# A change to a kernel

A Trainium2 kernel in Tile. Each change is traced through the code before it is run; then its result is given, and at the end why.

## The inputs

From the reference program:

~~~python
D_MODEL = 1024
BATCH = 1
SEQ = 1024
DEPTH = 1
DEC_BATCH = 8
DEC_SEQ = 8
PAST_LEN = 1024
PAGE_SIZE = 128
GLA_HEADS = 4
GLA_DK = 64
GLA_DV = D_MODEL // 2 // GLA_HEADS
GLA_RANK = 16
GLA_TEMP = 16.0
GLA_CHUNK = 64
SWA_HEADS = 8
SWA_HD = D_MODEL // 2 // SWA_HEADS
DILATED_PATTERNS = ((128, 1), (512, 4), (2048, 16))
WIN_MAX = 2048
MIX_WIDTH = GLA_HEADS * GLA_DV + SWA_HEADS * SWA_HD
D_FF = -(-8 * D_MODEL // (3 * 256)) * 256
EPS = 1e-6
PROJ_SIZES = (GLA_HEADS * GLA_DK, GLA_HEADS * GLA_DK, GLA_HEADS * GLA_DV, GLA_HEADS * GLA_DV,
              GLA_RANK, SWA_HEADS * SWA_HD, SWA_HEADS * SWA_HD, SWA_HEADS * SWA_HD)
PROJ_WIDTH = sum(PROJ_SIZES)
SPLIT_IDX = tuple(int(c) for c in np.cumsum(PROJ_SIZES)[:-1])
kernel_name = 'hymba_gla_dilated_swa_decode_step'
F32 = jnp.float32
_drawn_inputs = setup_inputs
def setup_inputs(seed: int = 0) -> dict:
    key = jax.random.key(seed)
    ks = jax.random.split(key, 20)
    def nrm(k, shape, scale):
        return jax.random.normal(k, shape, F32) * scale
    wb = min(WIN_MAX, PAST_LEN)
    return {
        'x_prompt': nrm(ks[0], (BATCH, SEQ, D_MODEL), 1.0),
        'x_sample': nrm(ks[1], (DEC_BATCH, DEC_SEQ, D_MODEL), 1.0),
        'state_gla': nrm(ks[2], (DEPTH, DEC_BATCH, GLA_HEADS, GLA_DK, GLA_DV), 1.0),
        'cache_swa_k': nrm(ks[3], (DEPTH, DEC_BATCH, wb, SWA_HEADS, SWA_HD), 1.0),
        'cache_swa_v': nrm(ks[4], (DEPTH, DEC_BATCH, wb, SWA_HEADS, SWA_HD), 1.0),
        'w_in': nrm(ks[5], (DEPTH, D_MODEL, PROJ_WIDTH), D_MODEL ** -0.5),
        'w_gate_up': nrm(ks[6], (DEPTH, GLA_RANK, GLA_HEADS * GLA_DK), GLA_RANK ** -0.5),
        'b_gate': nrm(ks[7], (DEPTH, GLA_HEADS * GLA_DK), 0.1),
        'g_mix_norm': 1.0 + nrm(ks[8], (DEPTH, D_MODEL), 0.02),
        'g_gla_norm': 1.0 + nrm(ks[9], (DEPTH, GLA_HEADS * GLA_DV), 0.02),
        'w_out': nrm(ks[10], (DEPTH, MIX_WIDTH, D_MODEL), MIX_WIDTH ** -0.5),
        'g_ffn_norm': 1.0 + nrm(ks[11], (DEPTH, D_MODEL), 0.02),
        'w_ffn_gate': nrm(ks[12], (DEPTH, D_MODEL, D_FF), D_MODEL ** -0.5),
        'w_ffn_up': nrm(ks[13], (DEPTH, D_MODEL, D_FF), D_MODEL ** -0.5),
        'w_ffn_down': nrm(ks[14], (DEPTH, D_FF, D_MODEL), D_FF ** -0.5),
        'g_final': 1.0 + nrm(ks[15], (D_MODEL,), 0.02),
    }
def setup_inputs(seed=0):
    import zlib
    import numpy as np
    out = dict(_drawn_inputs(seed))
    spreads = {}
    factors = {'g_gla_norm': 6.848, 'g_ffn_norm': 4.161, 'g_final': 2.859}
    for name, (base, spread) in spreads.items():
        noise = np.random.default_rng([zlib.crc32(name.encode()), seed]).standard_normal(out[name].shape)
        drawn = base * np.exp(spread * noise) if base else spread * noise
        out[name] = __import__('jax').numpy.asarray(drawn.astype(out[name].dtype))
    for name, factor in factors.items():
        out[name] = (out[name] * factor).astype(out[name].dtype)
    return out
~~~

## The kernel

This version passes the check below. Parts that the changes do not touch are left out, as marked.

~~~python
import math
from contextlib import ExitStack
import numpy as np
import concourse.bass as bass
import concourse.tile as tile
from concourse import mybir
from concourse.masks import make_identity
from concourse._compat import with_exitstack
F32 = mybir.dt.float32
F32R = mybir.dt.float32r
U32 = mybir.dt.uint32
I32 = mybir.dt.int32
AF = mybir.ActivationFunctionType
ALU = mybir.AluOpType
PSUM = bass.MemoryType.PSUM
P = 128
D = 1024
KT = D // P
T = 1024
NB = 8
NQ = 8
TS = NB * NQ
TT = T + TS
NTT = T // P
DFF = 2816
NF = DFF // P
EPS = 1e-6
CHUNKS = ((0, 384), (384, 384), (768, 320))
COL_QG, COL_KG, COL_VG, COL_R, COL_LR = 0, 256, 512, 1024, 1536
COL_QS, COL_KS, COL_VS = 1552, 2064, 2576
# ... lines 31 to 36 stand in the diff
GLA_TO = (72, 132)
GLA_W = (1.0, 1.75, 0.75, 1.0)
FILL_ALL = 312
LOW = 3000
def host_constants():
    slopes = 2.0 ** -(np.arange(8) + 1.0)
    def weight(delta, slope):
        count = (
            ((delta >= 0) & (delta <= 128)).astype(int)
# ... lines 46 to 49 left out
    row = np.arange(P)[:, None]
    res, u = row // 32, row % 32
# ... lines 52 to 54 left out
    for slope in slopes:
        w = weight(far, slope)
        w[:, 192:] = NEG
        bias_p.append(np.concatenate([w, weight(near, slope)], axis=1))
    bias_p = np.stack(bias_p)
    row = np.arange(P)
    r, b2, hh, q = row // 32, (row // 16) % 2, (row // 8) % 2, row % 8
    col = np.arange(768)
    idx = np.where(col < 512, 512 + col, 16 * ((col - 512) // 8) + (col - 512) % 8)
    tok = np.arange(TS)[None, :]
    parts = []
    for pair in range(4):
        slope = slopes[2 * pair + hh][:, None]
# ... lines 68 to 70 left out
        parts.append(np.concatenate([cache, new], axis=1))
# ... lines 72 to 95 left out
):
    nc = tc.nc
    mm = nc.tensor.matmul
    act = nc.scalar.activation
    vec = nc.vector
    pool = nc.gpsimd
    dma = nc.sync.dma_start
    xin = x_prompt.rearrange("a t d -> (a t) d")
    xsm = x_sample.rearrange("b t d -> (b t) d")
    yp = y_prompt.rearrange("a t d -> (a t) d")
    ys = y_sample.rearrange("b t d -> (b t) d")
    w_in, w_out, w_fg, w_fu, w_fd = w_in[0], w_out[0], w_fg[0], w_fu[0], w_fd[0]
    def open_pool(name, **kw):
        return tc.alloc_tile_pool(name=name, bufs=1, reuse_waits="tile", **kw)
    dram = open_pool("scratch", space=bass.MemoryType.DRAM)
    o_dram = dram.tile([D, TT], F32, name="o_dram")
    x_dram = dram.tile([P, KT, TT], F32, name="x_dram")
    psum = open_pool("psum", space=PSUM)
    const = open_pool("const", side="left")
    wpool = open_pool("weights", side="left")
    xpool = open_pool("xsplit", side="right")
    def bank(tag):
        return psum.tile([P, 512], F32, tag=tag, name=f"ps_{tag}", bufs=1 if tag in "AX" else 2)
    ident = const.tile([P, P], F32, name="ident")
    make_identity(nc, ident)
    gm = const.tile([P, KT], F32, name="gm")
    gf = const.tile([P, KT], F32, name="gf")
# ... lines 123 to 126 left out
    rstd_bc = const.tile([P, TT], F32, name="rstd_bc")
    def rsqrt(y, v, t):
        yi = y.bitcast(I32)
        vec.tensor_scalar(out=yi, in0=v.bitcast(I32), scalar1=1, scalar2=None, op0=ALU.logical_shift_right)
        vec.tensor_scalar(out=yi, in0=yi, scalar1=-1.0, scalar2=float(0x5F3759DF), op0=ALU.mult, op1=ALU.add)
        for _ in range(3):
# ... lines 133 to 135 left out
    def rms(y, ss, n, t):
        vec.tensor_scalar(out=ss, in0=ss, scalar1=1.0 / n, scalar2=EPS, op0=ALU.mult, op1=ALU.add)
        rsqrt(y, ss, t)
    def broadcast_rows(ps, cols, m, spare):
        vec.tensor_scalar(out=spare, in0=ident, scalar1=0.0, scalar2=cols, op0=ALU.mult, op1=ALU.add)
        nc.tensor.transpose(out=ps, in_=spare[:m, :], identity=ident[:m, :m])
    def split(hi, lo, raw, by=None):
        a = by.tensor_copy(out=hi, in_=raw) if by else act(out=hi, in_=raw, func=AF.Copy)
        return a, vec.tensor_tensor(out=lo, in0=raw, in1=hi.bitcast(F32), op=ALU.subtract)
    def fetch_w(src, scaled=False, room=None):
        nk = src.shape[0] // P
        pl, tag = room or (wpool, "wraw")
        raw = pl.tile([P, KT, P], F32, tag=tag, name=tag, bufs=1)[:, :nk]
        dma(out=raw, in_=src.rearrange("(k p) c -> p k c", p=P))
# ... lines 150 to 152 left out
    def split_w(raw, pin=False, by=None):
        nk = raw.shape[1]
        hi = wpool.tile([P, KT, P], F32R, tag="whi", name="whi", bufs=2)[:, :nk]
        lo = wpool.tile([P, KT, P], F32R, tag="wlo", name="wlo", bufs=2)[:, :nk]
# ... lines 157 to 160 left out
    def load_w(src, scaled=False, by=None, room=None):
        with tc.high_priority():
            return split_w(fetch_w(src, scaled, room), by=by)
    def mm3(ps, w, x, first=True, last=True):
        (whi, wlo), (xhi, xlo) = w, x
        n = len(whi)
        for k in range(n):
            mm(out=ps, lhsT=whi[k], rhs=xhi[k], start=first and k == 0, stop=False)
            mm(out=ps, lhsT=whi[k], rhs=xlo[k], start=False, stop=False)
            mm(out=ps, lhsT=wlo[k], rhs=xhi[k], start=False, stop=last and k == n - 1)
    xhi = xpool.tile([P, KT, TT], F32R, name="xhi")
    xlo = xpool.tile([P, KT, TT], F32R, name="xlo")
# ... lines 173 to 184 left out
        c0, n = CHUNKS[c]
        ps = bank("mm")
# ... lines 187 to 192 left out
    def evac_to(dst, scale=None):
# ... lines 194 to 204 left out
    for tt in range(NTT + 1):
        m = min(P, TT - tt * P)
        xr = start.tile([P, D], F32, tag="xr", name="xr", bufs=NTT + 1)
        dma(out=xr[:m], in_=xin[tt * P : tt * P + P] if tt < NTT else xsm)
        xrows.append(xr)
        if tt in (0, 2):
# ... lines 211 to 216 left out
        c0, n = CHUNKS[c]
        tiles = [(tt, min(P, TT - tt * P)) for tt in range(c0 // P, -(-(c0 + n) // P))]
        for i, (tt, m) in enumerate(tiles):
# ... lines 220 to 241 left out
        c0, n = CHUNKS[c]
        for tt, m in tiles:
# ... lines 244 to 251 left out
        cols = slice(tiles[0][0], tiles[-1][0] + 1)
        rms(rstd[:, cols], ss[:, cols], D, spare[:, cols])
        ps = bank("S")
        for i, (tt, m) in enumerate(tiles):
            fill = start.tile([P, P], F32, tag="fill", name="fill", bufs=2)
            broadcast_rows(ps[:, i * P : i * P + m], rstd[:, tt : tt + 1], m, fill)
        vec.tensor_copy(out=rstd_bc[:, c0 : c0 + n], in_=ps[:, :n])
# ... lines 259 to 272 left out
    tiles = stage(0)
    first_w[0] = split_w(first_w[0], pin=True)
    stats(0, tiles)
    tiles = stage(1, between(0, 0))
    first_w[1] = split_w(first_w[1], pin=True)
    stats(1, tiles)
    tiles = stage(2, between(1, 0))
# ... lines 280 to 284 left out
    for c0, n in CHUNKS:
        ps = bank("mm")
        xs = x_views(c0, n)
# ... lines 288 to 290 left out
        vec.tensor_tensor(out=lrT[0:32, c0 : c0 + n], in0=ps[0:32, :n], in1=rstd_bc[0:32, c0 : c0 + n], op=ALU.mult)
# ... lines 292 to 295 left out
        for dst, src in ((bg, b_gate), (gg, g_gla), (gf, g_ffn)):
# ... lines 297 to 313 left out
        for c0, n in CHUNKS:
# ... lines 315 to 318 left out
        vec.tensor_scalar(out=mn, in0=z, scalar1=0.0, scalar2=None, op0=ALU.min)
        vec.scalar_tensor_tensor(out=z, in0=mn, scalar=2.0, in1=z, op0=ALU.mult, op1=ALU.subtract)
        act(out=z, in_=z, func=AF.Exp)
        act(out=z, in_=z, func=AF.Ln, bias=1.0)
        vec.tensor_tensor(out=mn, in0=mn, in1=z, op=ALU.subtract)
        b = gla.tile([P, TT], F32, tag="bT", name="bT", bufs=2)
        vec.tensor_tensor_scan(out=b, data0=reset, data1=mn, initial=0.0, op0=ALU.mult, op1=ALU.add)
        bT.append(b)
    with tc.high_priority(offset=-LOW):
# ... lines 328 to 333 left out
    vec.tensor_scalar(out=ggh, in0=gg, scalar1=0.5, scalar2=None, op0=ALU.mult)
# ... lines 335 to 341 left out
            V = [gla.tile([P, 4, 256], F32, tag="V", name="V", bufs=3) for _ in range(2)]
# ... lines 343 to 345 left out
        V, Vs = values[g]
        vs = slice(i * P, (i + 1) * P)
        vT = big("vT")
        def after():
            for t0 in range(0, NTT, 4):
                ps = bank("T")
                for j in range(4):
                    nc.tensor.transpose(out=ps[:, j * P : (j + 1) * P], in_=vT[:, (t0 + j) * P : (t0 + j + 1) * P], identity=ident)
                act(out=V[t0 // 4][:, :, vs], in_=ps.rearrange("p (t f) -> p t f", f=P), func=AF.Copy)
            ps = bank("T")
            nc.tensor.transpose(out=ps[:TS, :P], in_=vT[:, T:], identity=ident)
            act(out=Vs[:TS, vs], in_=ps[:TS, :P], func=AF.Copy)
# ... lines 358 to 382 left out
    def load_o(pl, c, half):
        c0, n = CHUNKS[c]
        hi = pl.tile([P, 4, 384], F32R, tag="ohi", name="ohi", bufs=3)
        lo = pl.tile([P, 4, 384], F32R, tag="olo", name="olo", bufs=3)
        oraw = pl.tile([P, 4, 384], F32, tag="oraw", name="oraw", bufs=2)
        dma(out=oraw[:, :, :n], in_=o_dram[512 * half : 512 * half + 512, c0 : c0 + n].rearrange("(k p) t -> p k t", p=P))
        for k in range(4):
            split(hi[:, k, :n], lo[:, k, :n], oraw[:, k, :n])
        return [hi[:, k, :n] for k in range(4)], [lo[:, k, :n] for k in range(4)]
    def load_w_out(f, half):
        def room(name):
            return wpool.tile([P, KT, P], F32 if name == "wraw" else F32R, tag=name, name=name, bufs=1 if name == "wraw" else 2).rearrange(
                "p (k j) c -> p k (j c)", j=2)
        with tc.high_priority():
            raw, hi, lo = room("wraw"), room("whi"), room("wlo")
            src = w_out[512 * half : 512 * half + 512, f * P : (f + 2) * P]
            dma(out=raw, in_=src.rearrange("(k p) c -> p k c", p=P))
            split(hi, lo, raw)
        return [[[part[:, k, j * P : j * P + P] for k in range(4)] for part in (hi, lo)] for j in range(2)]
    def stream():
        after = load_w(w_in[:, jobs[0][0] : jobs[0][0] + P], scaled=True)
        for j, (_, _, begin) in enumerate(jobs):
# ... lines 405 to 422 left out
        after = load_w_out(0, 0)
        os = [load_o(outg, c, 0) for c in range(3)]
# ... lines 425 to 429 left out
                xa = outg.tile([P, 384], F32, tag="xa", name="xa", bufs=4)[:, :n]
# ... lines 431 to 445 left out
        with tc.high_priority(offset=-LOW):
            fill(upto)
    def fill_behind(ins, upto):
        with tc.issue_after(ins.ins), tc.high_priority(offset=-LOW):
            fill(int(upto))
    def gla_heads(g, q, k, V, Vs):
# ... lines 452 to 458 left out
        W = 512
        def tmp(name, bufs=1):
# ... lines 461 to 470 left out
        for b2 in range(2):
            for i in range(2):
                src = state_gla[0, :, 2 * g + i].rearrange("(c b) k v -> b k c v", b=2)[b2]
                dma(out=S0[64 * b2 : 64 * b2 + 64, :, i, :], in_=src)
        S = None
        for part in range(3):
            lo = part * W
            n = W if part < 2 else TS
            step = P if part < 2 else NQ
            ncmb = 4 if part < 2 else 1
# ... lines 481 to 486 left out
            AT = gla.tile([P, 2 * ncmb, npart], F32, tag="AT", name="AT", bufs=1)
            pool.memset(AT, 0.0)
            def view(a, h):
                return a.rearrange("p (n two h) -> p n two h", two=2, h=h)
            room = {}
# ... lines 492 to 512 left out
            for h in levels:
# ... lines 514 to 523 left out
                else:
                    for i in range(2):
                        pv = columns(i, ncmb * h).rearrange("p (x t) -> p x t", t=h)
                        for c in range(ncmb):
                            for a in range(0, P, 2 * h):
                                ins = mm(out=pv[a : a + h, c, :],
# ... lines 530 to 532 left out
                        for a in range(0, P, 2 * h):
                            vec.tensor_copy(out=AT[a : a + h, i * ncmb : (i + 1) * ncmb, a + h : a + 2 * h], in_=pv[a : a + h])
                    tick(ins, 0)
            banded(kp, qp, len(LEVELS))
            for j in range(nj):
                act(out=AT[32 * j : 32 * j + 32, :, 32 * j : 32 * j + 32], in_=comp[32 * j : 32 * j + 32], func=AF.Copy)
            E = tmp("E")[:, :n]
            act(out=E, in_=bp, func=AF.Exp, scale=1.0 / 16.0)
            qE = tmp("qE")[:, :n]
            vec.tensor_tensor(out=qE, in0=qp, in1=E, op=ALU.mult)
            kd = tmp("kd")[:, :n]
            last = bp.rearrange("p (c t) -> p c t", t=step)[:, :, step - 1 : step].broadcast_to([P, n // step, step])
            pool.tensor_tensor(out=kd.rearrange("p (c t) -> p c t", t=step), in0=last,
                               in1=bp.rearrange("p (c t) -> p c t", t=step), op=ALU.subtract)
            act(out=kd, in_=kd, func=AF.Exp, scale=1.0 / 16.0)
            vec.tensor_tensor(out=kd, in0=kp, in1=kd, op=ALU.mult)
            kps = bank("T")
            ktok = tmp("ktok")
            for c in range(ncmb):
                nc.tensor.transpose(out=kps[:npart, c * P : c * P + P], in_=kd[:, c * P : c * P + npart], identity=ident)
            act(out=ktok[:npart, : ncmb * P], in_=kps[:npart, : ncmb * P], func=AF.Copy)
            ssg = gla.tile([P, 8], F32, tag="ssg", name="ssg", bufs=2)
# ... lines 555 to 568 stand in the diff
                    ups = bank("T")
                    for i in range(2):
                        ins = mm(out=ups[64 * i : 64 * i + 64, :P], lhsT=ktok[:, c * P + 64 * i : c * P + 64 * i + 64],
                           rhs=V[part][:, c, i * P : (i + 1) * P], start=True, stop=True)
                    Sn = gla.tile([P, P], F32, tag="S", name="S", bufs=3)
                    if S is None:
                        vec.tensor_copy(out=Sn, in_=ups[:, :P])
                    else:
                        vec.scalar_tensor_tensor(out=Sn, in0=S, scalar=E[:, c * P + P - 1 : c * P + P],
                                                 in1=ups[:, :P], op0=ALU.mult, op1=ALU.add)
                    S = Sn
                    tick(ins, 1)
                normed(otok, ssg, 8)
                for i in range(2):
                    ps = bank("T")
                    for c in range(4):
                        ins = nc.tensor.transpose(out=ps[:, c * P : (c + 1) * P], in_=otok[:, 2 * c + i, :], identity=ident)
                    act(out=oT[i][:, lo : lo + n], in_=ps, func=AF.Copy)
                tick(ins, 2)
            else:
# ... lines 589 to 591 left out
                qv = qE.rearrange("p (c b t) -> p c b t", b=2, t=NQ)
                ev = E.rearrange("p (c b t) -> p c b t", b=2, t=NQ)
                for i in range(2):
                    hs = slice(64 * i, 64 * i + 64)
                    for b2 in range(2):
                        bs = slice(64 * b2, 64 * b2 + 64)
                        vec.tensor_copy(out=qm[bs, i, :].rearrange("p (c x) -> p c x", x=80)[:, :, NQ * b2 : NQ * b2 + NQ], in_=qv[hs, :, b2, :])
                        vec.tensor_copy(out=el[bs, :, i], in_=ev[hs, :, b2, NQ - 1])
# ... lines 600 to 652 left out
    def attn_pair(p):
# ... lines 654 to 660 left out
        for w in range(0, NTT, 4):
            ws = slice(w * P, (w + 4) * P)
# ... lines 663 to 669 left out
        for i, own in enumerate(heads):
            src = qr[own, T:].rearrange("p (r b q) -> p r b q", b=2, q=NQ)
# ... lines 672 to 674 left out
        V = att.tile([P, NTT, P], F32, tag="V", name="V", bufs=2)
        for t0 in range(0, NTT, 4):
# ... lines 677 to 680 left out
                rows = V[:, t0 : t0 + 4] if src is vr else smp.tile([P, 4, P], F32, tag="raw", name="stg", bufs=6)
                act(out=rows, in_=ps.rearrange("p (t f) -> p t f", f=P), func=AF.Copy)
                dma(out=dst[:, t0 : t0 + 4, fs], in_=rows)
        ps = bank("T")
        nc.tensor.transpose(out=ps[:TS, 0:P], in_=kr[:, T:], identity=ident)
        last = nc.tensor.transpose(out=ps[:TS, P : 2 * P], in_=vr[:, T:], identity=ident)
# ... lines 687 to 689 left out
        dma(out=cks[:, fs], in_=stg)
        dma(out=cvs[:, fs], in_=vnew)
        vf = Vf[p % 2]
        rows = cv_prompt[0, 0].rearrange("(c r) h e -> c r (h e)", r=4)
# ... lines 694 to 718 left out
                sb = att.tile([P, 480], F32, tag="P", name="P", bufs=6)
                st = att.tile([P, 3], F32, tag="st", name="st", bufs=8)
# ... lines 721 to 729 left out
        def outputs(gq, Ps):
# ... lines 731 to 748 left out
            for i in range(2 if far else 0):
                ps = bank("T")
                for cb, m in far:
                    for x in range(2):
                        last = nc.tensor.transpose(out=ps[:m, (2 * cb + x) * P : (2 * cb + x + 1) * P],
# ... lines 754 to 758 left out
            for j, (kt, a, b, e) in enumerate(steps):
                for i, own in enumerate(heads):
                    last = mm(out=av[own, a:b], lhsT=V[:, kt, own], rhs=pt[i][:, e : e + (b - a) // P, :],
# ... lines 762 to 770 left out
            for x in range(2):
                xs = slice(x * P, x * P + P)
# ... lines 773 to 780 left out
        for _ in sample:
            pass
    def sample_steps(p, qbd, knew, vnew):
        fs = slice(p * P, (p + 1) * P)
        sb = smp.tile([P, 832], F32, tag="sb", name="sb", bufs=1)
        dma(out=sb, in_=bias_s[p])
        st = smp.tile([P, 4], F32, tag="st", name="st", bufs=2)
        def load(src, b2, t):
            raw = smp.tile([P, 4, P], F32, tag="raw", name="raw", bufs=6)
# ... lines 790 to 797 left out
        def keys(b2, t):
            raw = load(cache_k, b2, t)
# ... lines 800 to 810 left out
        for t in range(6):
            c0 = (t % 4) * P
# ... lines 813 to 820 left out
        vec.tensor_tensor_reduce(out=sb[:, 512:832], in0=s[:, :320], in1=sb[:, 512:832], scale=-1.0, scalar=st[:, 0:1],
                                 op0=ALU.add, op1=ALU.min, accum_out=st[:, 1:2])
        act(out=sb, in_=sb, func=AF.Exp, scale=-1.0, bias=st[:, 1:2], accum_out=st[:, 2:3])
        vec.reciprocal(out=st[:, 3:4], in_=st[:, 2:3])
        act(out=sb, in_=sb, func=AF.Copy, scale=st[:, 3:4])
        pT = smp.tile([P, 7, P], F32, tag="pT", name="pT", bufs=1)
        for t0 in (0, 4):
# ... lines 828 to 831 left out
            if t0:
                nc.tensor.transpose(out=ps[:TS, nt * P : (nt + 1) * P], in_=sb[:, 6 * P :], identity=ident)
                act(out=pT[:TS, 6, :], in_=ps[:TS, nt * P : (nt + 1) * P], func=AF.Copy)
            act(out=pT[:, t0 : t0 + nt, :], in_=ps[:, : nt * P].rearrange("p (t q) -> p t q", q=P), func=AF.Copy)
        yield
        av = bank("X")
        mm(out=av[:, :256], lhsT=pT[:TS, 6, :], rhs=vnew.unsqueeze(1).broadcast_to([TS, 2, P]), start=True, stop=False)
        for t in range(6):
            vts = [load(cache_v, b2, t) for b2 in range(2)]
            for b2 in range(2):
                for r in range(4):
                    rs = slice(32 * r, 32 * r + 32)
                    mm(out=av[rs, b2 * P : (b2 + 1) * P], lhsT=pT[:, t, rs], rhs=vts[b2][:, r, :], start=False, stop=t == 5 and b2 == 1)
            yield
        avs = smp.tile([P, 256], F32, tag="avs", name="avs", bufs=1)
        vec.tensor_copy(out=avs, in_=av[:, :256])
        ps = bank("T")
        osT = smp.tile([P, TS], F32, tag="osT", name="osT", bufs=1)
        for b2 in range(2):
            nc.tensor.transpose(out=ps[:, b2 * P : (b2 + 1) * P], in_=avs[:, b2 * P : (b2 + 1) * P], identity=ident)
            pv = ps[:, b2 * P : (b2 + 1) * P].rearrange("p (r b i q) -> p r b i q", b=2, i=2, q=NQ)
            ov = osT.rearrange("p (r b q) -> p r b q", b=2, q=NQ)
            for i in range(2):
                own = slice(64 * i, 64 * i + 64)
                vec.tensor_copy(out=ov[own, :, b2, :], in_=pv[own, :, b2, i, :])
        dma(out=o_dram[512 + p * P : 512 + (p + 1) * P, T:], in_=osT)
    for p in range(4):
        attn_pair(p)
    fill(1000)
    assert filled[0] == FILL_ALL
# ... lines 862 to 1031 stand in the diff
_OUTS = [(1, T, D), (NB, NQ, D), (1, 1, 4, 64, 128), (1, NB, 4, 64, 128),
         (1, 1, T, 8, 64), (1, 1, T, 8, 64), (1, NB, NQ, 8, 64), (1, NB, NQ, 8, 64)]
def kernel(**inputs):
    import concourse.bacc as _bacc
    from concourse.bass_utils import run_bass_kernel_spmd as _run
    nc = _bacc.Bacc("TRN2", target_bir_lowering=False, num_devices=1)
    arrays, args = {}, []
    named = [(n, np.ascontiguousarray(inputs[n])) for n in _INS] + list(host_constants().items())
    for name, a in named:
        arrays[f"in_{name}_dram"] = a
        args.append(nc.dram_tensor(f"in_{name}_dram", a.shape, mybir.dt.from_np(a.dtype), kind="ExternalInput").ap())
    for i, shape in enumerate(_OUTS):
        args.append(nc.dram_tensor(f"out_{i}_dram", shape, F32, kind="ExternalOutput").ap())
# ... lines 1045 to 1048 left out
~~~

## The check

Each version is built for the chip and then run in the instruction-level simulator with its race detector on. The run must end, and the outputs must be finite and agree with the reference within bounds. A version can fail by a data race, a semaphore race, a deadlock, NaN or inf, wrong values, a read of memory that it has not written, or a refusal by the build. The simulator fills memory that was never written with NaN and refuses most reads of bytes that still belong to an earlier tile. Tile gives a tile its slot at its first write; tiles of one tag take their slots in the order in which the code first writes them, while other ready work may be reordered; a deadlock over slots is found when the kernel is built.

## Change 1, to the kernel above

~~~diff
--- before.py
+++ after.py
@@ -31,6 +31,7 @@
 LEVELS = (16, 8, 4, 2, 1)
 NEG = -1.0e30
 BIG = 5
+NH = TT // 4
 FILL_AT = (156, 199, 242, 273, 306)
 FILL_FIRST = 6
 GLA_FROM = (28, 76)
@@ -555,14 +556,16 @@
             if part < 2:
                 otok = gla.tile([P, 8, P], F32, tag="otok", name="otok", bufs=2)
                 for c in range(ncmb):
-                    tt = part * 4 + c
+                    halves = (slice(0, 64), slice(64, 128))
+                    os_ = [bank("AX"[i])[:, :P] for i in range(2)]
                     for i in range(2):
-                        o = bank("AX"[i])[:, :P]
-                        hs = slice(64 * i, 64 * i + 64)
-                        mm(out=o, lhsT=AT[:, i * ncmb + c, :], rhs=V[part][:, c, i * P : (i + 1) * P],
-                           start=True, stop=S is None)
-                        if S is not None:
-                            mm(out=o, lhsT=qE[hs, c * P : c * P + P], rhs=S[hs, :], start=False, stop=True)
+                        for ts in halves:
+                            mm(out=os_[i][ts], lhsT=AT[:, i * ncmb + c, ts], rhs=V[part][:, c, i * P : (i + 1) * P],
+                               start=True, stop=S is None)
+                    for ts in halves if S is not None else ():
+                        for i, hs in enumerate(halves):
+                            mm(out=os_[i][ts], lhsT=qE[hs, c * P + ts.start : c * P + ts.stop], rhs=S[hs, :], start=False, stop=True)
+                    for i, o in enumerate(os_):
                         x = 2 * c + i
                         vec.tensor_copy(out=otok[:, x, :], in_=o)
                         square_sum(o, ssg[:, x : x + 1])
@@ -862,170 +865,320 @@
     smp.release()
     att.release()
     big_pool.release()
-    late = open_pool("late", side="left")
-    h = late.tile([P, KT, TT], F32, name="h")
-    ff = open_pool("hn", side="right")
-    hhi = ff.tile([P, KT, TT], F32R, name="hhi")
-    hlo = ff.tile([P, KT, TT], F32R, name="hlo")
+    late = open_pool("late", side="right")
+    bx = open_pool("bx", side="right")
+    ffp = open_pool("ffn", side="left")
     outp = open_pool("outp", side="left")
+    def residual():
+        return late.tile([P, KT, 2 * NH], F32, name="h", tag="h", bufs=1)
+    h = [residual(), None]
     ones = outp.tile([P, 1], F32, name="ones")
     vec.memset(ones, 1.0)
-    os = [load_o(outp, c, 1) for c in range(3)]
-    sq_acc = [outp.tile([P, 384], F32, tag="acc", name="acc", bufs=3) for _ in CHUNKS]
-    for f in range(KT):
-        if f % 2 == 0:
-            ws = load_w_out(f, 1)
-        for c, (c0, n) in enumerate(CHUNKS):
-            cs = slice(c0, c0 + n)
-            xa = outp.tile([P, 384], F32, tag="xa", name="xa", bufs=4)[:, :n]
-            dma(out=xa, in_=x_dram[:, f, cs])
-            ps = bank("mm")
-            mm3(ps[:, :n], ws[f % 2], os[c])
-            vec.tensor_tensor(out=h[:, f, cs], in0=ps[:, :n], in1=xa, op=ALU.add)
-            act(out=hhi[:, f, cs], in_=h[:, f, cs], func=AF.Copy, scale=gf[:, f : f + 1])
-            vec.scalar_tensor_tensor(out=hlo[:, f, cs], in0=h[:, f, cs], scalar=gf[:, f : f + 1],
-                                     in1=hhi[:, f, cs].bitcast(F32), op0=ALU.mult, op1=ALU.subtract)
-            if f == 0:
-                act(out=sq_acc[c][:, :n], in_=h[:, f, cs], func=AF.Square)
+    def load_rows(c0):
+        hi = outp.tile([P, 4, NH], F32R, tag="ohi", name="ohi", bufs=4)
+        lo = outp.tile([P, 4, NH], F32R, tag="olo", name="olo", bufs=4)
+        for k in range(0, 4, 2):
+            oraw = outp.tile([P, 2, NH], F32, tag="oraw", name="oraw", bufs=3)
+            dma(out=oraw, in_=o_dram[512 + k * P : 512 + (k + 2) * P, c0 : c0 + NH].rearrange("(k p) t -> p k t", p=P))
+            split(hi[:, k : k + 2], lo[:, k : k + 2], oraw)
+        return [hi[:, k] for k in range(4)], [lo[:, k] for k in range(4)]
+    def out_half(hf):
+        os = [load_rows(2 * NH * hf + NH * n) for n in range(2)]
+        sq_acc = outp.tile([P, 2 * NH], F32, tag="acc", name="acc", bufs=2)
+        for f in range(KT):
+            if f % 2 == 0:
+                ws = load_w_out(f, 1)
+            for n in range(2):
+                cs = slice(NH * n, NH * n + NH)
+                xs = x_dram[:, f, 2 * NH * hf + NH * n : 2 * NH * hf + NH * n + NH]
+                xa = outp.tile([P, NH], F32, tag="xa", name="xa", bufs=3)
+                dma(out=xa, in_=xs)
+                ps = bank("mm")[:, :NH]
+                mm3(ps, ws[f % 2], os[n])
+                row = xa if hf else h[0][:, f, cs]
+                vec.tensor_tensor(out=row, in0=ps, in1=xa, op=ALU.add)
+                if hf:
+                    dma(out=xs, in_=xa)
+                if f == 0:
+                    act(out=sq_acc[:, cs], in_=row, func=AF.Square)
+                else:
+                    sq = outp.tile([P, NH], F32, tag="sq", name="sq", bufs=2)
+                    act(out=sq, in_=row, func=AF.Square)
+                    pool.tensor_tensor(out=sq_acc[:, cs], in0=sq_acc[:, cs], in1=sq, op=ALU.add)
+        tiles = [(j, min(P, 2 * NH - j * P)) for j in range(-(-2 * NH // P))]
+        st = outp.tile([P, 3, len(tiles)], F32, tag="st", name="st", bufs=2)
+        vec.memset(st, 1.0)
+        ps = bank("A")
+        for j, m in tiles:
+            mm(out=ps[:m, j : j + 1], lhsT=sq_acc[:, j * P : j * P + m], rhs=ones, start=True, stop=True)
+        for j0, j1, m in ((0, len(tiles) - 1, P), (len(tiles) - 1, len(tiles), tiles[-1][1])):
+            vec.tensor_copy(out=st[:m, 0, j0:j1], in_=ps[:m, j0:j1])
+        rms(st[:, 1, :], st[:, 0, :], D, st[:, 2, :])
+        rows = outp.tile([P, len(tiles), P], F32, tag="rows", name="rows", bufs=1)
+        vec.tensor_copy(out=rows, in_=st[:, 1, :].unsqueeze(2).broadcast_to([P, len(tiles), P]))
+        rb = [bank("A"), bank("X")]
+        for j, m in tiles:
+            nc.tensor.transpose(out=rb[j // 4][:, j % 4 * P : j % 4 * P + m], in_=rows[:m, j, :], identity=ident[:m, :m])
+        t0 = 2 * NH * hf
+        vec.tensor_copy(out=rstd_bc[:, t0 : t0 + 512], in_=rb[0])
+        vec.tensor_copy(out=rstd_bc[:, t0 + 512 : t0 + 2 * NH], in_=rb[1][:, : 2 * NH - 512])
+    ORDER = (("M1", "A11", 0, "a", True), ("M6", "S2", 4, "b", True), ("M5", "S1", 3, "c", True), ("M7", "S3", 5, "b", False),
+             ("M2", "A12", 1, "a", False), ("M3", "S4", 2, "c", False), ("M4", "A22", 6, "b", False))
+    def blocks(src, w):
+        raw = {}
+        turn = [0]
+        def room(name):
+            t = raw[name] = ffp.tile([P, KT * P], F32, tag="raw", name="raw", bufs=6)[:, :w]
+            return t
+        for name, m, k in (("A11", 0, 0), ("A21", 1, 0), ("A22", 1, 1), ("A12", 0, 1)):
+            src(room(name), m, k)
+        add = lambda out, a, b, op: pool.tensor_tensor(out=out, in0=raw[a], in1=raw[b], op=op)
+        add(room("S1"), "A21", "A22", ALU.add)
+        add(raw["A21"], "A11", "A21", ALU.subtract)
+        raw["S3"] = raw["A21"]
+        def parts(name):
+            if name == "S2":
+                add(raw["A11"], "S1", "A11", ALU.subtract)
+                raw["S2"] = raw["A11"]
+            if name == "S4":
+                add(raw["A12"], "A12", "S2", ALU.subtract)
+                raw["S4"] = raw["A12"]
+            pair = []
+            for part in ("whi", "wlo"):
+                if wturn[0] % 3 < 2:
+                    t = wpool.tile([P, KT, P], F32R, tag=part, name=part, bufs=2).rearrange("p k c -> p (k c)")
+                else:
+                    t = ffp.tile([P, KT * P], F32R, tag=part, name=part, bufs=1)
+                pair.append(t[:, :w])
+            wturn[0] += 1
+            split(*pair, raw[name])
+            return pair
+        return parts
+    wturn = [0]
+    def winograd(src, w, view, x, nk, after):
+        with tc.high_priority():
+            parts = blocks(src, w)
+        banks = {"a": psum2.tile([P, 2, 512], F32, tag="a", name="ps_a", bufs=1)[:, :, :NH]}
+        for name, block, slot, bk, first in ORDER:
+            with tc.high_priority():
+                hi, lo = (view(part) for part in parts(block))
+            if bk not in banks:
+                banks[bk] = psum2.tile([P, 2, 512], F32, tag=bk, name=f"ps_{bk}", bufs=2 if bk == "b" else 1)[:, :, :NH]
+            for s in range(2):
+                for k in range(nk):
+                    xhi, xlo = x(k, slot)
+                    one = lambda l, r, i: mm(out=banks[bk][:, s], lhsT=l[:, k, s], rhs=r, start=first and k == 0 and i == 0,
+                                             stop=k == nk - 1 and i == 2, skip_group_check=not first)
+                    one(hi, xhi, 0)
+                    one(hi, xlo, 1)
+                    one(lo, xhi, 2)
+            after(name, banks)
+    def temps():
+        return [ffp.tile([P, 2, NH], F32, tag=t, name=t, bufs=b) for t, b in (("s1", 2), ("u2", 1), ("v5", 1))]
+    def new_block():
+        return ffp.tile([P, 4, NH], F32, tag="B", name="B", bufs=2)
+    def operand(pl, B, tag):
+        t = ffp.tile([P, 4, NH], F32, tag="T", name="T", bufs=1)
+        sub = lambda out, a, b: pool.tensor_tensor(out=out, in0=a, in1=b, op=ALU.subtract)
+        sub(t[:, 0], B[:, 3], B[:, 0])
+        sub(t[:, 2], B[:, 2], B[:, 3])
+        sub(t[:, 1], B[:, 2], t[:, 0])
+        sub(t[:, 3], B[:, 1], t[:, 1])
+        hi, lo = (pl.tile([P, 7, NH], F32R, tag=f"{tag}{part}", name=f"{tag}{part}", bufs=4 if tag == "x" else 3) for part in ("hi", "lo"))
+        split(hi[:, 0:3], lo[:, 0:3], B[:, 0:3])
+        split(hi[:, 3:7], lo[:, 3:7], t)
+        return hi, lo
+    def norm_half(hf):
+        t0 = 2 * NH * hf
+        xs = []
+        for k in range(0, KT, 2):
+            B = new_block()
+            for j, v in ((0, B[:, 0:4:3]), (1, B[:, 1:3])):
+                if hf:
+                    dma(out=v, in_=x_dram[:, k + j, t0 : t0 + 2 * NH].rearrange("p (n t) -> p n t", t=NH))
+                vec.scalar_tensor_tensor(
+                    out=v, in0=v if hf else h[0][:, k + j].rearrange("p (n t) -> p n t", t=NH), scalar=gf[:, k + j : k + j + 1],
+                    in1=rstd_bc[:, t0 : t0 + 2 * NH].rearrange("p (n t) -> p n t", t=NH), op0=ALU.mult, op1=ALU.mult)
+            xs.append(operand(bx, B, "x"))
+        return xs
+    def gate_up(i, xs):
+        s1, u2, v5 = temps()
+        B = new_block()
+        def src(t, m, k):
+            cols = slice((2 * i + m) * P, (2 * i + m + 1) * P)
+            t = t.rearrange("p (s k c) -> p s k c", s=2, c=P)
+            for s, wt in enumerate((w_fg, w_fu)):
+                dma(out=t[:, s], in_=wt[:, cols].rearrange("(k two p) c -> two p k c", two=2, p=P)[k])
+        def made(slot, c, eng):
+            act(out=B[:, slot], in_=c[:, 0], func=AF.Silu)
+            eng.tensor_tensor(out=B[:, slot], in0=B[:, slot], in1=c[:, 1], op=ALU.mult)
+        def after(name, ps):
+            add = lambda out, a, b: vec.tensor_tensor(out=out, in0=a, in1=ps[b], op=ALU.add)
+            if name == "M1":
+                act(out=s1, in_=ps["a"], func=AF.Copy)
+            elif name == "M6":
+                add(u2, s1, "b")
+            elif name == "M5":
+                add(v5, s1, "c")
+            elif name == "M7":
+                add(v5, v5, "b")
+                made(2, v5, pool)
+            elif name == "M2":
+                made(0, ps["a"], vec)
+            elif name == "M3":
+                add(u2, u2, "c")
+                made(3, u2, pool)
             else:
-                sq = outp.tile([P, 384], F32, tag="sq", name="sq", bufs=2)
-                act(out=sq[:, :n], in_=h[:, f, cs], func=AF.Square)
-                pool.tensor_tensor(out=sq_acc[c][:, :n], in0=sq_acc[c][:, :n], in1=sq[:, :n], op=ALU.add)
-    st = outp.tile([P, 3, NTT + 1], F32, name="st")
-    vec.memset(st, 1.0)
-    tiles = [(c, j, 3 * c + j, min(P, n - j * P)) for c, (_, n) in enumerate(CHUNKS) for j in range(-(-n // P))]
-    ps = bank("A")
-    for c, j, t, m in tiles:
-        mm(out=ps[:m, t : t + 1], lhsT=sq_acc[c][:, j * P : j * P + m], rhs=ones, start=True, stop=True)
-    vec.tensor_copy(out=st[:, 0, :NTT], in_=ps[:, :NTT])
-    vec.tensor_copy(out=st[:TS, 0, NTT:], in_=ps[:TS, NTT : NTT + 1])
-    rms(st[:, 1, :], st[:, 0, :], D, st[:, 2, :])
-    rows = outp.tile([P, NTT + 1, P], F32, name="rows")
-    vec.tensor_copy(out=rows, in_=st[:, 1, :].unsqueeze(2).broadcast_to([P, NTT + 1, P]))
-    rb = [bank(tag)[:, :n] for tag, (_, n) in zip("ATT", CHUNKS)]
-    for c, j, t, m in tiles:
-        nc.tensor.transpose(out=rb[c][:, j * P : j * P + m], in_=rows[:m, t, :], identity=ident[:m, :m])
-    for c, (c0, n) in enumerate(CHUNKS):
-        vec.tensor_copy(out=rstd_bc[:, c0 : c0 + n], in_=rb[c])
+                add(s1, s1, "b")
+                made(1, s1, pool)
+        winograd(src, KT * P, lambda t: t.rearrange("p (s k c) -> p k s c", s=2, c=P),
+                 lambda k, slot: [part[:, slot] for part in xs[k]], KT // 2, after)
+        return B
+    def down(i, gs, h):
+        n = len(gs)
+        hv = h.rearrange("p (q m) (n t) -> p q m n t", m=2, t=NH)
+        for q in range(0, KT // 2, 2):
+            s1, u2, v5 = temps()
+            def src(t, m, k):
+                w = w_fd[2 * i * P : 2 * (i + n) * P].rearrange("(j two p) d -> two p j d", two=2, p=P)[k]
+                w = w.rearrange("p j (q m c) -> p m j q c", m=2, c=P)
+                t = t.rearrange("p (j q c) -> p j q c", q=2, c=P)
+                for j in range(n):
+                    dma(out=t[:, j], in_=w[:, m, j, q : q + 2])
+            def after(name, ps):
+                to = lambda m, n: hv[:, q : q + 2, m, n]
+                add = lambda out, a, b: vec.tensor_tensor(out=out, in0=a, in1=ps[b], op=ALU.add)
+                more = lambda out, a: pool.tensor_tensor(out=out, in0=out, in1=a, op=ALU.add)
+                if name == "M1":
+                    act(out=s1, in_=ps["a"], func=AF.Copy)
+                    more(to(1, 0), s1)
+                elif name == "M6":
+                    add(u2, s1, "b")
+                    more(to(0, 1), u2)
+                elif name == "M5":
+                    add(v5, s1, "c")
+                    more(to(1, 1), v5)
+                else:
+                    o, bk = {"M7": (to(1, 1), "b"), "M2": (to(0, 0), "a"), "M3": (to(0, 1), "c"), "M4": (to(1, 0), "b")}[name]
+                    add(o, o, bk)
+            winograd(src, n * 2 * P, lambda t: t.rearrange("p (j q c) -> p j q c", q=2, c=P),
+                     lambda k, slot: [part[:, slot] for part in gs[k]], n, after)
+    for hf in range(2):
+        out_half(hf)
+        if hf == 0:
+            xs = norm_half(0)
     outp.release()
-    ffp = open_pool("ffn", side="left")
-    def ff_up(f):
-        wg_, wu_ = load_w(w_fg[:, f * P : (f + 1) * P]), load_w(w_fu[:, f * P : (f + 1) * P], room=(ffp, "wuraw"))
-        ghi = ffp.tile([P, TT], F32R, tag="ghi", name="ghi", bufs=4)
-        glo = ffp.tile([P, TT], F32R, tag="glo", name="glo", bufs=4)
-        for c0, n in CHUNKS:
-            cs = slice(c0, c0 + n)
-            xv = ([hhi[:, k, cs] for k in range(KT)], [hlo[:, k, cs] for k in range(KT)])
-            pg, pu = bank("mm"), bank("S")
-            mm3(pg[:, :n], ([wg_[0][:, k, :] for k in range(KT)], [wg_[1][:, k, :] for k in range(KT)]), xv)
-            mm3(pu[:, :n], ([wu_[0][:, k, :] for k in range(KT)], [wu_[1][:, k, :] for k in range(KT)]), xv)
-            gt = ffp.tile([P, 384], F32, tag="gt", name="gt", bufs=2)[:, :n]
-            ut = ffp.tile([P, 384], F32, tag="ut", name="ut", bufs=2)[:, :n]
-            vec.tensor_tensor(out=gt, in0=pg[:, :n], in1=rstd_bc[:, cs], op=ALU.mult)
-            act(out=gt, in_=gt, func=AF.Silu)
-            vec.tensor_tensor(out=ut, in0=pu[:, :n], in1=rstd_bc[:, cs], op=ALU.mult)
-            pool.tensor_tensor(out=gt, in0=gt, in1=ut, op=ALU.mult)
-            split(ghi[:, cs], glo[:, cs], gt)
-        return ghi, glo
-    def load_down(f):
-        with tc.high_priority():
-            raw = wpool.tile([P, D], F32, tag="wraw", name="wd_raw", bufs=1)
-            dma(out=raw, in_=w_fd[f * P : (f + 1) * P, :])
-            hi = ffp.tile([P, D], F32R, tag="wdhi", name="wdhi", bufs=3)
-            lo = ffp.tile([P, D], F32R, tag="wdlo", name="wdlo", bufs=3)
-            split(hi, lo, raw)
-        return hi, lo
-    def ff_down(gs, ws, c, banks="TATX", then=lambda k: None):
-        c0, n = CHUNKS[c]
-        cs = slice(c0, c0 + n)
-        for k in range(KT):
-            ks = slice(k * P, (k + 1) * P)
-            ps = bank(banks[k % 4])
-            mm3(ps[:, :n], ([w[0][:, ks] for w in ws], [w[1][:, ks] for w in ws]),
-                ([g[0][:, cs] for g in gs], [g[1][:, cs] for g in gs]))
-            vec.tensor_tensor(out=h[:, k, cs], in0=h[:, k, cs], in1=ps[:, :n], op=ALU.add)
-            then(k)
-    gs, ws = {}, {}
-    for f in range(NF):
-        gs[f] = ff_up(f)
-        ws[f] = load_down(f)
-        if f % 2 == 0 and f >= 2:
-            for c in range(3):
-                ff_down([gs[f - 2], gs[f - 1]], [ws[f - 2], ws[f - 1]], c)
+    psum.release()
+    psum2 = open_pool("psum2", space=PSUM)
+    bh = open_pool("bh", side="right")
     fin = open_pool("fin", side="left")
     gfin = fin.tile([P, D], F32, name="gfin")
     dma(out=gfin, in_=g_final.partition_broadcast(P))
-    def final(c, half, st, ps):
-        for j, m in enumerate(row_tiles[c]):
-            t0 = CHUNKS[c][0] + j * P
-            ps[j][half] = bank(("mm", "S", "T")[j])
-            for k in range(4):
-                nc.tensor.transpose(out=ps[j][half][:m, k * P : (k + 1) * P], in_=h[:, 4 * half + k, t0 : t0 + m], identity=ident)
-            if c != cl:
-                act(out=ys_[j][:m, 512 * half : 512 * half + 512], in_=ps[j][half][:m], func=AF.Square,
-                    accum_out=st[:m, 3 * half + j : 3 * half + j + 1])
+    out_rows = lambda t0, m: yp[t0 : t0 + m] if t0 < T else ys[t0 - T : t0 - T + m]
+    def final_rows(hf, t0, m):
+        st = fin.tile([P, 4], F32, tag="st", name="st", bufs=2)
+        vec.memset(st, 1.0)
+        ps = psum2.tile([P, 2, 512], F32, tag="b", name="ps_y", bufs=2)
+        y = wpool.tile([P, KT, P], F32, tag="wraw", name="y", bufs=1).rearrange("p (f k) c -> p f (k c)", f=2)
+        c0 = t0 - 2 * NH * hf
+        for k in range(KT):
+            nc.tensor.transpose(out=ps[:m, k // 4, k % 4 * P : k % 4 * P + P], in_=h[hf][:, k, c0 : c0 + m], identity=ident)
+        act(out=y[:m], in_=ps[:m], func=AF.Square, accum_out=st[:m, 0:1])
+        rms(st[:, 1:2], st[:, 0:1], D, st[:, 2:3])
+        vec.scalar_tensor_tensor(out=y[:m], in0=ps[:m], scalar=st[:m, 1:2], in1=gfin[:m].rearrange("p (f c) -> p f c", f=2),
+                                 op0=ALU.mult, op1=ALU.mult)
+        dma(out=out_rows(t0, m), in_=y[:m].rearrange("p f c -> p (f c)"))
+    for hf in range(2):
+        gs = {}
+        for i in range(NF // 2):
+            B = gate_up(i, xs)
+            if hf and i == NF // 2 - 1:
+                break
+            gs[i] = operand(bh, B, "g")
+            if i % 2 == 0 and i >= 2:
+                if hf == 0 and i == NF // 2 - 1:
+                    xs = norm_half(1)
+                down(i - 2, [gs[i - 2], gs[i - 1]], h[hf])
+            if hf and i == 0:
+                for t0 in range(0, 2 * NH, P):
+                    final_rows(0, t0, min(P, 2 * NH - t0))
+                h[1] = residual()
+                dma(out=h[1], in_=x_dram[:, :, 2 * NH :])
+        if hf == 0:
+            down(NF // 2 - 1, [gs[NF // 2 - 1]], h[0])
+    whole = [t.rearrange("p s n -> p (s n)")[:, : 4 * NH].rearrange("p (k n) -> p k n", k=2)
+             for t in (bh.tile([P, 7, NH], F32R, tag=f"g{part}", name=f"g{part}", bufs=3) for part in ("hi", "lo"))]
+    wd = []
+    for j in range(2):
+        with tc.high_priority():
+            raw = ffp.tile([P, KT * P], F32, tag="raw", name="raw", bufs=6)
+            dma(out=raw, in_=w_fd[(NF - 2 + j) * P : (NF - 1 + j) * P, :])
+            pair = [wpool.tile([P, KT, P], F32R, tag=part, name=part, bufs=2).rearrange("p k c -> p (k c)") for part in ("whi", "wlo")]
+            split(*pair, raw)
+            wd.append(pair)
+    down(NF // 2 - 3, [gs[NF // 2 - 3], gs[NF // 2 - 2]], h[1])
+    for slot, k, n in ((0, 0, 0), (3, 0, 1), (1, 1, 0), (2, 1, 1)):
+        split(*(t[:, k, n * NH : n * NH + NH] for t in whole), B[:, slot])
     gcol = fin.tile([P, KT], F32, name="gcol")
     with nc.allow_non_contiguous_dma(reason="small parameter vector"):
         dma(out=gcol, in_=g_final.rearrange("(k p) -> p k", p=P))
     one = fin.tile([P, 1], F32, name="one")
     vec.memset(one, 1.0)
-    cl, (l0, ln) = len(CHUNKS) - 1, CHUNKS[-1]
-    acc, last = (fin.tile([P, 384], F32, name=nm) for nm in ("acc", "last"))
+    acc, last = (ffp.tile([P, 4, NH], F32, tag="B", name=nm, bufs=2)[:, 0:2].rearrange("p n t -> p (n t)")[:, :384] for nm in ("acc", "last"))
     pool.memset(acc, 0.0)
     pool.memset(last, 0.0)
-    def finish(k):
-        hk = h[:, k, l0 : l0 + ln]
-        sq = acc if k == 0 else last if k == KT - 1 else fin.tile([P, 384], F32, tag="sq", name="sq", bufs=2)
-        act(out=sq[:, :ln], in_=hk, func=AF.Square)
+    TAIL = ((2 * NH, 224), (2 * NH + 224, 320))
+    def finish(k, c0, n):
+        hk = h[1][:, k, c0 : c0 + n]
+        sq = acc if k == 0 else last if k == KT - 1 else ffp.tile([P, 2, NH], F32, tag="s1", name="sq", bufs=2).rearrange("p n t -> p (n t)")
+        act(out=sq[:, :n], in_=hk, func=AF.Square)
         if 0 < k < KT - 1:
-            pool.tensor_tensor(out=acc[:, :ln], in0=acc[:, :ln], in1=sq[:, :ln], op=ALU.add)
+            pool.tensor_tensor(out=acc[:, :n], in0=acc[:, :n], in1=sq[:, :n], op=ALU.add)
         vec.tensor_scalar(out=hk, in0=hk, scalar1=gcol[:, k : k + 1], scalar2=None, op0=ALU.mult)
-    row_tiles = [[min(P, n - j * P) for j in range(-(-n // P))] for _, n in CHUNKS]
-    for c, (c0, n) in enumerate(CHUNKS):
-        st = fin.tile([P, 12], F32, tag="st", name="st", bufs=2)
-        vec.memset(st, 1.0)
-        ps = [[None, None] for _ in row_tiles[c]]
-        ys_ = [wpool.tile([P, D], F32, tag=("wraw", "whi", "wlo")[j], name="y", bufs=min(2, 1 + j)) for j in range(len(row_tiles[c]))]
-        down = [gs[NF - 2], gs[NF - 1]], [ws[NF - 2], ws[NF - 1]], c, "AXAX"
-        if c == cl:
-            ff_down(*down, finish)
-            sums = bank("A")
-            for j in range(3):
-                for part in (acc, last):
-                    mm(out=sums[:, j : j + 1], lhsT=part[:, j * P : j * P + P], rhs=one, start=part is acc, stop=part is last)
-            vec.tensor_copy(out=st[:, 0:3], in_=sums[:, 0:3])
-        else:
-            ff_down(*down)
-        for half in range(2):
-            final(c, half, st, ps)
-        if c != cl:
-            vec.tensor_tensor(out=st[:, 0:3], in0=st[:, 0:3], in1=st[:, 3:6], op=ALU.add)
-        rms(st[:, 6:9], st[:, 0:3], D, st[:, 9:12])
-        for j, m in enumerate(row_tiles[c]):
-            y = ys_[j]
-            for half in range(2):
-                hs = slice(512 * half, 512 * half + 512)
-                if c == cl:
-                    if half == 0:
-                        act(out=y[:m, hs], in_=ps[j][half][:m], func=AF.Copy, scale=st[:m, 6 + j : 7 + j])
-                    else:
-                        vec.tensor_scalar(out=y[:m, hs], in0=ps[j][half][:m], scalar1=st[:m, 6 + j : 7 + j], scalar2=None,
-                                          op0=ALU.mult)
-                elif half == 1 and j < 2:
-                    act(out=y[:m, hs], in_=ps[j][half][:m], func=AF.Copy, scale=st[:m, 6 + j : 7 + j])
-                    pool.tensor_tensor(out=y[:m, hs], in0=y[:m, hs], in1=gfin[:m, hs], op=ALU.mult)
-                else:
-                    vec.scalar_tensor_tensor(out=y[:m, hs], in0=ps[j][half][:m], scalar=st[:m, 6 + j : 7 + j],
-                                             in1=gfin[:m, hs], op0=ALU.mult, op1=ALU.mult)
-            tt = c0 // P + j
-            dma(out=yp[tt * P : tt * P + P] if tt < NTT else ys, in_=y[:m])
+    for t, (t0, n) in enumerate(TAIL):
+        c0 = t0 - 2 * NH
+        cs = slice(c0, c0 + n)
+        for k in range(0, KT, 2):
+            ks = [slice(kk * P, kk * P + P) for kk in (k, k + 1)]
+            ps = psum2.tile([P, 2, 512], F32, tag="b", name="ps_d", bufs=2)
+            for j in range(2):
+                mm3(ps[:, j, :n], [[w[part][:, ks[j]] for w in wd] for part in range(2)], [[g[:, i, cs] for i in range(2)] for g in whole])
+            vec.tensor_tensor(out=h[1][:, k : k + 2, cs], in0=h[1][:, k : k + 2, cs], in1=ps[:, :, :n], op=ALU.add)
+            if t:
+                finish(k, c0, n)
+                finish(k + 1, c0, n)
+        rows = [(j * P, min(P, n - j * P)) for j in range(-(-n // P))]
+        if t == 0:
+            for j, m in rows:
+                final_rows(1, t0 + j, m)
+    st = fin.tile([P, 12], F32, name="st_last")
+    vec.memset(st, 1.0)
+    sums = psum2.tile([P, 2, 512], F32, tag="b", name="sums", bufs=2)
+    for j in range(3):
+        for part in (acc, last):
+            mm(out=sums[:, 0, j : j + 1], lhsT=part[:, j * P : j * P + P], rhs=one, start=part is acc, stop=part is last)
+    vec.tensor_copy(out=st[:, 0:3], in_=sums[:, 0, 0:3])
+    ps = [psum2.tile([P, 2, 512], F32, tag=tag, name="ps_y", bufs=2 if tag == "b" else 1) for tag in "acb"]
+    for half in range(2):
+        for j, m in rows:
+            for k in range(4):
+                nc.tensor.transpose(out=ps[j // P][:m, half, k * P : k * P + P], in_=h[1][:, 4 * half + k, c0 + j : c0 + j + m], identity=ident)
+    rms(st[:, 6:9], st[:, 0:3], D, st[:, 9:12])
+    for j, m in rows:
+        i = j // P
+        y = wpool.tile([P, KT, P], F32, tag=("wraw", "whi", "wlo")[i], name="y", bufs=min(2, 1 + i)).rearrange("p (f k) c -> p f (k c)", f=2)
+        act(out=y[:m, 0], in_=ps[i][:m, 0], func=AF.Copy, scale=st[:m, 6 + i : 7 + i])
+        vec.tensor_scalar(out=y[:m, 1], in0=ps[i][:m, 1], scalar1=st[:m, 6 + i : 7 + i], scalar2=None, op0=ALU.mult)
+        for lo, hi in ((0, m),) if t0 + j >= T or t0 + j + m <= T else ((0, T - t0 - j), (T - t0 - j, m)):
+            dma(out=out_rows(t0 + j + lo, hi - lo), in_=y[lo:hi].rearrange("p f c -> p (f c)"))
     fin.release()
     ffp.release()
-    ff.release()
+    bh.release()
+    bx.release()
     late.release()
     wpool.release()
     const.release()
-    psum.release()
+    psum2.release()
     dram.release()
 _INS = ["x_prompt", "x_sample", "state_gla", "cache_swa_k", "cache_swa_v", "w_in", "w_gate_up", "b_gate",
         "g_mix_norm", "g_gla_norm", "w_out", "g_ffn_norm", "w_ffn_gate", "w_ffn_up", "w_ffn_down", "g_final"]
~~~

### Trace

1. Hunks in order.
   - `NH = TT // 4` is new: 1088 // 4 = 272.
   - The GLA output now writes banks "A" and "X" in two 64-row halves, and `tt` goes.
   - `late` moves to the right side. New pools are `bx`, `ffp` and `outp`, with `h` as [P, 8, 544] under tag "h" (bufs 1).
   - `out_half` works one half of the tokens at a time, with half 1 written back to `x_dram`.
   - `blocks`, `winograd`, `operand`, `norm_half`, `gate_up` and `down` replace `ff_up` and `ff_down`. Their tags are "raw" (6), "whi"/"wlo" (wpool 2, ffp 1), "s1" (2), "u2" (1), "v5" (1), "B" (2), "T" (1), "x…" (4) and "g…" (3).
   - `psum` is released and `psum2` holds tags a (1), b (2), c (1), two banks each.
   - The tail has `whole`, `wd`, `TAIL`, `finish` and `final_rows`.

2. GLA halves. For c = 0 of part 0, S is None, so each bank gets two matmuls with `start=True, stop=True`, on partitions 0-63 and 64-127. Does the second `start` wipe the first's bits? The Trainium skill's PSUM page says the clear covers the bank times the quadrants written, and these halves share no quadrant. For c = 1 the S terms follow with `start=False` on the same columns, so they add. In that loop row tile 0 goes to bank A and row tile 64 to bank X, so adjacent different row tiles use different banks. `tt` has no printed reader left. This closes on `out=os_[i][ts]`.

3. `out_half(0)`. `load_rows(0)` and `load_rows(272)` take 2 of the 4 "ohi" slots, and half 1 takes the other two. There are five tiles of 128, 128, 128, 128 and 32 rows. `st` is memset to 1 before the copies `(0, 4, P)` and `(4, 5, 32)`, so rows 32-127 of column 4 are defined. The transposes put four tiles in bank A and 32 columns in bank X, and the copies read 512 and 32 columns. All bytes read are written.

4. Half 1 stores the sum with `dma(out=xs, in_=xa)` over the `x_dram` range that it read. Later readers are `norm_half(1)` and `dma(out=h[1], in_=x_dram[:, :, 2 * NH :])`. They go through the same DRAM tile, so Tile's dependency tracking orders them.

5. Space at the out phase: wpool 20480, late 17408, bx 8 × 7616 = 60928. ffp: raw 24576, whi and wlo 8192, s1 4352, u2 and v5 4352, B 8704, T 4352, giving 54528. outp: 34816 + 6528 + 3264 + 2176 + 4352 + 128 + 2560 + 32 = 53856. The sum is 207200 of about 212,800. Printed const tiles (ident 512, gm and gf 64, rstd_bc 4352) bring it to 212128, leaving about 700 bytes. Lines 123 to 126 are left out, so the total cannot be closed, but nothing printed exceeds the limit. In the FFN phase bh adds 45696 while outp is gone, and fin is about 4.3 KB, which is less. PSUM: 2 + 4 + 2 = 8 banks, exact.

6. Algebra. `operand` forms T1 = B12 − B11, T3 = B22 − B12, T2 = B22 − T1 and T4 = B21 − T2. `blocks` forms S1 = A21 + A22, S3 = A11 − A21, S2 = S1 − A11 and S4 = A12 − S2. Bank a ends as M1 + M2 = C11, `u2` as M1 + M6 + M5 + M3 = C12, `v5` as M1 + M5 + M6 + M7 = C22, and `s1` + b as M1 + M6 + M7 + M4 = C21. Output slots 0, 3, 2, 1 agree with the input layout. In-place reuse: A11 is split at M1 before S2 overwrites it, and A12 is split at M2 before S4. The values are right.

7. Accumulation across reads. Bank b is started by M6, read by VectorE, then continued by M7 and M4 with `start=False`. The bits persist, and the hardware allows a synchronised mid-group read per the PSUM page; here each product's last matmul into a bank has `stop=True` before the read. Only M1, M6 and M5 carry `first`, once in each bank. GpSimd operands are all SBUF: `made(0, ps["a"], vec)` keeps the PSUM case on VectorE.

8. Slots in the main loop. "g" has 3: gs[0], gs[1], gs[2] are live when `down(0, …)` runs, then gs[3] and gs[4] reuse the first two. At i = 10 of half 0, `norm_half(1)` reuses the four x slots after `gate_up(10, xs)` has been traced. In half 1, `h[1]` takes the only "h" slot after `final_rows(0, …)` has read `h[0]`. "raw" needs 5 per product against 6 slots, and each product's blocks are consumed by its own splits. `parts` cycles two wpool slots and one ffp slot, each consumed by its own matmuls. These orders all advance.

9. End of half 1. The loop breaks at i = 10, with gs[8] and gs[9] unread. `whole` takes the third "g" slot, that of gs[7], read by `down(6, …)`. That is the 22nd tile of the tag, and it lands on the 19th's slot, which is free.

10. Next comes `wd`. For j = 0 and 1, `pair = [wpool.tile(… tag=part … bufs=2) … for part in ("whi", "wlo")]` followed by `split(*pair, raw)`. After both trips the two "whi" and the two "wlo" slots of wpool hold wd[0] and wd[1]. Who reads them? Only `mm3(ps[:, j, :n], [[w[part][:, ks[j]] for w in wd] …` in the TAIL loop, through its second trip.

11. Between them stands `down(NF // 2 - 3, [gs[NF // 2 - 3], gs[NF // 2 - 2]], h[1])`. It runs two products of seven parts each, and `parts` takes `wpool.tile(… tag=part, bufs=2)` whenever `wturn[0] % 3 < 2`. Seven consecutive turns always include at least four such turns. Could the ffp slot carry it alone? No: that branch is used only when the remainder is 2. The first wpool part of this `down` is first written after both `wd` splits in code order, so it needs wd[0]'s slot.

12. Can wd[0] be released early by running TAIL matmuls ahead? They write `ps_d`, tag "b", bufs 2. Its first write follows the b tiles of both products of `down`, and those need parts M6, M7 and M4. Three successive turns, M6, M5 and M7, include a wpool turn, so the b tile cannot finish without a wpool slot. Furthermore TAIL's `vec.tensor_tensor(out=h[1][:, k : k + 2, cs], …)` must follow `down`'s updates of `h[1]`, and each `ps_d` is freed only by that add. With eight `ps_d` tiles and two slots, wd's last reader cannot be reached before `down` ends. The cycle is: `down` part → slot of wd[0] → TAIL `mm3` → PSUM b and `h[1]` → `down`.

13. Would `tc.high_priority()` change it? It raises the `wd` splits and the parts, but first writes of one tag stay in code order, so wd precedes the parts on any schedule. There is no printed release of `wd` before TAIL.

14. Remaining places. `acc` and `last` take the two "B" slots, and their memsets come after the splits into `whole` read the last B. `finish` covers 320 columns of 384 zeroed ones. The final y tiles use the wpool tags after the matmuls. The row split at T = 1024 falls inside a tile and is handled by the two-range loop. These close.

15. Weighing: the slot cycle on "whi" and "wlo" is certain on every schedule and is met while the kernel is built. The close space total is a possible refusal, not shown by the printed lines. The forecast is a deadlock.

Verdict before the run: it deadlocks (chance of passing: 4 in 100).

### Result

The version deadlocked.

~~~text
DeadlockException: Deadlock detected!
Tile whi_17368 (needed by I-17370, InstActivation from kernel.py::144) is waiting for a slot of tag 'whi' (without tag= or offset=, a tile's tag is its name) of pool 'weights' (bufs=2); all of that tag's slots are held by whi_17339, whi_17345.
Tile raw_17500 (needed by I-17501, InstDMACopy from kernel.py::1047) is waiting for a slot of tag 'raw' (without tag= or offset=, a tile's tag is its name) of pool 'ffn' (bufs=6); all of that tag's slots are held by raw_17352, raw_17355, raw_17358, raw_17361, raw_17364, raw_17497.
If the tiles on a line above must be live at the same time, raise bufs= for their tag or give some of them another tag.
  line 1198, in kernel: with tile.TileContext(nc, schedule_with_timeline_sim=True) as tc:
~~~

## Trying a fix

Steps 10 to 12 found it: `whi_17339` and `whi_17345` are the two `wd` parts, `whi_17368` the first part of `down(8, …)`; `raw_17500` is a later wait behind it. The `down` call must precede the `wd` block, freeing both slots for `wd`.

~~~diff
--- before.py
+++ after.py
@@ -1109,4 +1109,5 @@
     whole = [t.rearrange("p s n -> p (s n)")[:, : 4 * NH].rearrange("p (k n) -> p k n", k=2)
              for t in (bh.tile([P, 7, NH], F32R, tag=f"g{part}", name=f"g{part}", bufs=3) for part in ("hi", "lo"))]
+    down(NF // 2 - 3, [gs[NF // 2 - 3], gs[NF // 2 - 2]], h[1])
     wd = []
     for j in range(2):
@@ -1117,5 +1118,4 @@
             split(*pair, raw)
             wd.append(pair)
-    down(NF // 2 - 3, [gs[NF // 2 - 3], gs[NF // 2 - 2]], h[1])
     for slot, k, n in ((0, 0, 0), (3, 0, 1), (1, 1, 0), (2, 1, 1)):
         split(*(t[:, k, n * NH : n * NH + NH] for t in whole), B[:, slot])
~~~

Every part of `down` is now first written, and consumed, before `wd` takes the two wpool slots; the TAIL matmuls then release them for the final `y` tiles. `whole` still takes the free third "g" slot. No tile, size or count changes, so the space total stays. The remaining risk is a fault after this point, in the tail's PSUM slots or its values, that the deadlock hid; the recount of both finds none. Chance of passing: 85 in 100.

The patched version passed the check.

The patched version passed the check, so the slot cycle is gone and the check met no later fault behind it; it was not run on a chip. The patch cures the fault for the check by a move alone: it gives up splitting `wd` ahead of the last `down` and keeps the rest of the change. "must precede" is too strong: the `bx` slots, last read by the last `gate_up`, are another place for `wd`, though that was not run.

## Why change 1 failed

The check section states the rule that decides the case: one tag's tiles are first written in code order. A tile that waits for a slot therefore deadlocks if every slot it could take is freed only by a reader that itself depends on the waiting tile.

Before the change, `load_down` kept its split weights in ffp under "wdhi" and "wdlo", three slots each, apart from the rotating "whi" and "wlo" of wpool, so no "whi" or "wlo" tile waited for them.

On a chip. The build stops while the instructions are being ordered, so no program exists and nothing reaches a chip.

The trace in hindsight. Steps 10 to 12 decided it, and the runs bear them out. Step 1 is wrong in "New pools are `bx`, `ffp` and `outp`": the diff keeps the line that opens `outp` and only moves the opening of `ffp` earlier, and the new pools are `bx`, `psum2` and `bh`. One sentence of step 14 is false: "The row split at T = 1024 falls inside a tile". The last TAIL rows start at 768, 896 and 1024, so T is a tile edge and the two-range branch never runs. Step 11's "at least four" holds. More exactly, half 0 runs 23 products and half 1 runs 19 before this `down`, so 42 × 7 = 294 turns precede it; 294 % 3 = 0, and M1 itself is the blocked part. Step 5 left the space total open because of left-out lines. The patched version keeps the same pools and passes, so space is settled, as are the algebra and the GLA halves under this check.

To carry over. When a tile is written early into a tag that other code also uses, list the tiles that the code before its last reader writes in that tag. If one of them finds every slot held for a reader that itself depends on it, the order deadlocks.
